# A change to a kernel

A Trainium2 kernel in raw Bass. Each change is traced through the code before it is run; then its result is given, and at the end why.

## The inputs

From the reference program:

~~~python
D_MODEL = 1024
BATCH = 1
SEQ = 256
DEPTH = 2
N_A_LAYERS = DEPTH // 2
N_B_LAYERS = DEPTH - N_A_LAYERS
CONV_WIDTH = 3
D_FF = 2816
N_HEADS = 8
QK_NOPE_DIM = 128
QK_ROPE_DIM = 64
V_HEAD_DIM = 128
Q_LORA_RANK = 512
KV_LORA_RANK = 256
ROPE_THETA = 10000.0
RMS_EPS = 1e-6
Q_BLOCK = 128
DEPTH_2 = 1
GRID_W = 64
CTX_LEN = 256
N_MIXERS = 3
EPS = 1e-6
D_FF_2 = 4 * D_MODEL
N_DIRS = 2
GLA_HEADS = 4
GLA_DK = D_MODEL // 2
GLA_DV = D_MODEL
GLA_HK = GLA_DK // GLA_HEADS
GLA_HV = GLA_DV // GLA_HEADS
GLA_IN = 2 * GLA_DK + 2 * GLA_DV
GLA_GATE_RANK = 16
GLA_TAU = 16.0
GLA_CHUNK = 64
MLSTM_HEADS = 4
MLSTM_INNER = 2 * D_MODEL
MLSTM_HD = MLSTM_INNER // MLSTM_HEADS
MLSTM_QKV_BLOCK = 4
MLSTM_N_BLOCKS = MLSTM_INNER // MLSTM_QKV_BLOCK
MLSTM_CONV = 4
MLSTM_CHUNK = 64
POOL_WINDOWS = (2, 4, 8, 16)
POOL_GROUP = D_MODEL // len(POOL_WINDOWS)
_drawn_inputs = setup_inputs
def setup_inputs(seed=0):
    out = dict(first_inputs(seed))
    for name, value in second_inputs(seed + 1).items():
        if name != "x":
            out[name + "_2"] = value
    return out
def setup_inputs(seed=0):
    import zlib
    import numpy as np
    out = dict(_drawn_inputs(seed))
    spreads = {}
    factors = {'b_mix_norm': 8.0,
     'b_q_norm': 8.0,
     'kv_in_norm': 8.0,
     'kv_norm': 8.0,
     'ffn_norm': 3.268,
     'final_norm': 2.715,
     'ada_b_2': 3.254,
     'norm1_g_2': 6.989,
     'norm2_g_2': 19.681,
     'gla_b_a_2': 6.241,
     'gla_g_head_2': 8.0,
     'final_g_2': 7.732}
    for name, (base, spread) in spreads.items():
        noise = np.random.default_rng([zlib.crc32(name.encode()), seed]).standard_normal(out[name].shape)
        drawn = base * np.exp(spread * noise) if base else spread * noise
        out[name] = jnp.asarray(drawn.astype(out[name].dtype))
    for name, factor in factors.items():
        out[name] = (out[name] * factor).astype(out[name].dtype)
    return out
~~~

## The kernel

This version passes the check below. Parts that the changes do not touch are left out, as marked.

~~~python
from contextlib import ExitStack, contextmanager
import numpy as np
import concourse.bass as bass
from concourse import mybir
F32 = mybir.dt.float32
F32R = mybir.dt.float32r
ALU = mybir.AluOpType
ACT = mybir.ActivationFunctionType
AX = mybir.AxisListType
P = 128
T = 256
D = 1024
DC = D // P
FF = 2816
FC = FF // P
HEADS = 8
HP = HEADS // 2
# ... lines 18 to 23 left out
QK_SCALE = (128 + 64) ** -0.5
GLA_SCALE = 128 ** -0.5
INV_TAU = 1.0 / 16.0
RING = 4
LEAD = 3
BLK = 8
LATE = 4
SIDE = 4
OUT_PARTS = ((0, 4), (4, 6), (6, 8))
# ... lines 33 to 51 stand in the diff
    late = iter([*range(2 * DC, 3 * DC), *range(4 * DC, 5 * DC)])
    for u, n in ((8, 1), (12, 1), (16, 1), (20, 1), (29, 1), (33, 1), (34, 1), (35, 1), (36, 1), (37, 1), (38, 2), (39, 2),
                 (40, 2)):
        after[PHASE_AT["ctx_gate"] + u] = [next(late) for _ in range(n)]
    for j in range(8):
        after[PHASE_AT["mlp_up"] + LEAD + 4 * j + 3] = [5 * DC + j]
# ... lines 58 to 64 left out
POS = [p for p, (kind, _) in enumerate(ORDER) if kind == "w"]
SIDE_TILES = [*range(DC, 2 * DC), *range(3 * DC, 4 * DC)]
# ... lines 67 to 72 stand in the diff
                  ("b_gate", 8), ("b_ada", 48), ("conv_mix", 3 * DC),
                  ("conv0", 3 * 2 * FC), ("conv1", 3 * 2 * FC)]:
    VEC[_name] = sum(n for _, n in VEC.values()), _n
NVEC = sum(n for _, n in VEC.values())
CST = {}
for _name, _n in [("ones", P), ("eps", P), ("ident", P), ("mask_f", 4 * P), ("mask_b", 2 * P),
                  ("sums_f", 3 * P), ("sums_b", 3 * P), ("halves", 4), ("all_but_bias", 1)]:
# ... lines 80 to 86 stand in the diff
    def __init__(self, eng):
# ... lines 88 to 101 left out
    def sig(self, ins, sem, by=1):
        self.n[sem.name] = self.n.get(sem.name, 0) + by
        ins.then_inc(sem, by)
# ... lines 105 to 108 left out
    def loop(self, times, per):
# ... lines 110 to 113 left out
        for name in {*self.n, *self.per}:
            k = self.n.get(name, 0) - self.start.get(name, 0)
            assert k == self.per.get(name, 0), (name, k, self.per.get(name, 0))
            self.n[name] = self.start.get(name, 0) + k * times
        self.i, self.per = None, {}
def at(t, k):
    return t[:, k * T:(k + 1) * T] if isinstance(k, int) else t[:, bass.ds(k * T, T)]
def ctx_chunks(beside, m):
    return [k for k in range(DC) if max(k - 1, 0) == m] if beside else []
def program(nc, stream, xT, ctxT, vec, cst, rot, wa2, crow, out):
    ctx = ExitStack()
    def sb(name, cols, dt=F32, stack=ctx, rows=P):
        return stack.enter_context(nc.sbuf_tensor(name, [rows, cols], dt))
    with ctx:
# ... lines 128 to 133 left out
        wa2s = sb("wa2s", D, rows=GATE_ROWS)
        wa2r = sb("wa2r", D, F32R, rows=GATE_ROWS)
        t1 = sb("t1", T, F32R, rows=GATE_ROWS)
# ... lines 137 to 148 left out
        xhi = sb("xhi", DC * T, F32R, stage)
        xlo = sb("xlo", DC * T, F32R, stage)
# ... lines 151 to 156 left out
        yhi = sb("yhi", FC * T, F32R, stage)
        ylo = sb("ylo", FC * T, F32R, stage)
# ... lines 159 to 176 left out
        qr = sb("qr", HP * T, F32, stage)
        kn = sb("kn", HEADS * T, F32, stage)
        kr = sb("kr", 2 * T, F32, stage)
# ... lines 180 to 195 left out
        rt = sb("rt", 4 * T, F32, stage)
# ... lines 197 to 236 left out
        ps = [ctx.enter_context(nc.psum_tensor(f"ps{i}", [P, 512], F32)) for i in range(8)]
# ... lines 238 to 241 left out
        def ev(name):
            if name not in named:
                named[name] = ctx.enter_context(nc.semaphore(name))
            return named[name]
# ... lines 246 to 250 left out
        pe_units = ev("pe_units")
        tile_read = ev("tile_read")
        xhi_ready = ev("xhi_ready")
        x_ready = ev("x_ready")
# ... lines 255 to 274 left out
        def rot_of(name):
            return rt_tab[:, ROT[name][0]:ROT[name][0] + ROT[name][1]]
# ... lines 277 to 281 left out
        def _(sp):
# ... lines 283 to 288 left out
            half = DC * T // 2
            sp.dma_start(vt[:, :], vec).then_inc(ev("gains"), 16)
            sp.dma_start(h[:, 0:half], xT[:, 0:half]).then_inc(ev("x_loaded0"), 16)
            load(0)
            sp.dma_start(h[:, half:], xT[:, half:]).then_inc(ev("x_loaded1"), 16)
# ... lines 294 to 308 left out
            sp.dma_start(rt_tab[:, :], rot).then_inc(ev("tables_late"), 16)
# ... lines 310 to 320 left out
            for name in ("down0", "down1"):
                first = POS[PHASE_AT[name]] // RING * RING
                with sp.Fori(0, (first - done) // RING) as g:
                    load_group(g * RING + done, g * RING + done - RING)
                done = -(-POS[PHASE_AT[name] + 3 * DC] // RING) * RING
# ... lines 326 to 330 left out
            for n, (first, last) in enumerate(OUT_PARTS):
                sp.wait_ge(ev("out_chunk"), n + 1)
                sp.dma_start(out[:, first * T:last * T], h[:, first * T:last * T]).then_inc(ev("stored"), 16)
# ... lines 334 to 339 stand in the diff
                pool.memset(unused, 0.0).then_inc(ev("zeros"), 1)
        @block.tensor
        def _(pe):
# ... lines 343 to 345 left out
            def tile_free(n, lag):
                if c.i is not None:
                    pe.wait_ge(tile_read, c.i * tiles_per[0] + (n - lag + 1))
                elif n - lag + 1 > 0:
                    pe.wait_ge(tile_read, n - lag + 1)
            def slot_of_next_unit():
# ... lines 352 to 354 left out
                if per and u >= PHASE_AT["mlp_down"]:
# ... lines 356 to 359 left out
            def units(n, K, hi, lo, sizes=(BLK,), lag=RING, chunks=None, then=None, after=0, final=None, both=None):
                blk, begin = 0, 0
                if chunks is not None and then is None:
                    pair = [slot_of_next_unit() for _ in range(2)]
                    for j in range(2):
                        tile_free(tile[0] + j, lag)
                    for k in range(K):
                        c.take(chunks)
                        for j, slot in enumerate(pair):
                            dst = ps[(tile[0] + j) % lag][:, 0:T]
                            w = slice(slot * D + k * P, slot * D + (k + 1) * P)
                            pe.matmul(dst, whi[:, w], at(hi, k), start=(k == 0), stop=False)
                            pe.matmul(dst, whi[:, w], at(lo, k), start=False, stop=False)
                            last = pe.matmul(dst, wlo[:, w], at(hi, k), start=False, stop=(k == K - 1))
                            if k == K - 1:
                                c.sig(last, pe_units)
                    blk, begin = 2 * K, 2
                for j in range(begin, n):
                    slot = slot_of_next_unit()
                    for b in range(sizes[j % len(sizes)]):
                        t, k = tile[0] + blk // K, blk % K
                        if k == 0:
                            tile_free(t, lag)
                        dst = ps[t % lag][:, 0:T]
                        w = slice(slot * D + b * P, slot * D + (b + 1) * P)
                        if chunks is not None and j == 0 and begin == 0:
                            c.take(chunks)
                        if final is not None and k >= K - LATE and (k == K - 1 or blk < K):
                            pe.wait_ge(y_ready, final - (K - 1 - k))
                        if both is None:
                            pe.matmul(dst, whi[:, w], at(hi, k), start=(k == 0), stop=False)
                            pe.matmul(dst, whi[:, w], at(lo, k), start=False, stop=False)
                        else:
                            halves = both[:, :].rearrange("p (s n) -> p s n", s=2)[:, :, k * T:(k + 1) * T]
                            pe.matmul(ps[t % lag][:, 0:2 * T], whi[:, w], halves, start=(k == 0), stop=False)
                        last = pe.matmul(dst, wlo[:, w], at(hi, k), start=False, stop=(k == K - 1))
                        blk += 1
                    c.sig(last, pe_units)
                    if then is not None and j == after:
                        then()
                tile[0] += blk // K
            def looped(times, n, K, hi, lo, sizes=(BLK,), lag=RING, final=None, both=None):
                t = tile[0]
                tiles_per[0] = sum(sizes[j % len(sizes)] for j in range(n)) // K
                with c.loop(times, {"unit": n, pe_units: n}):
                    units(n, K, hi, lo, sizes, lag, final=final, both=both)
                tile[0] = t + times * tiles_per[0]
            def moving(parts, hi, lo, between={}, n_tiles=4, banks=(0, 1, 2, 3)):
                for j, unit in enumerate(parts):
                    slot = slot_of_next_unit()
                    for half, (k, pair, first, final) in enumerate(unit):
                        w = slice(slot * D + half * 512, slot * D + (half + 1) * 512)
                        for tk in range(2):
                            t = tile[0] + 2 * pair + tk
                            dst = ps[banks[t % RING]][:, :]
                            tok = slice(k * T + tk * P, k * T + (tk + 1) * P)
# ... lines 416 to 420 left out
                    c.sig(last, pe_units)
# ... lines 422 to 426 left out
            def stat_of(pieces, width=T):
                c.n["root_ready"] = c.n.get("stat_ready", 0)
                c.again(root_ready)
                for k, piece in enumerate(pieces):
                    last = pe.matmul(STAT[:, 0:width], ones, piece, start=(k == 0), stop=(k == len(pieces) - 1))
                c.sig(last, stat_ready)
            def stat():
                c.take(ssum_ready, 8)
                stat_of([ssum[:, 0:T]])
            def column_stat_of(pieces):
                c.n["root_ready"] = c.n.get("stat_ready", 0)
                c.again(root_ready)
                for tk in range(2):
                    for k, piece in enumerate(pieces):
# ... lines 441 to 456 left out
            units(3 * DC, DC, xhi, xlo, chunks=x_ready, then=first_stat, after=1)
            units(DC, DC, yhi, ylo, chunks=y_ready)
            units(4, DC, xhi, xlo, chunks=x_ready, then=stat)
            looped(FC // 2 - 1, 4, DC, xhi, xlo)
# ... lines 461 to 477 stand in the diff
                slot = slot_of_next_unit()
# ... lines 479 to 486 stand in the diff
                        pe.matmul(dst, whi[:, w], at(chi, k), start=(k == 0), stop=False)
                        pe.matmul(dst, whi[:, w], at(clo, k), start=False, stop=False)
                        last = pe.matmul(dst, wlo[:, w], at(chi, k), start=False, stop=(k == RQ - 1))
# ... lines 490 to 500 stand in the diff
                    keys = (q + 1) * P
                    pe.matmul(o, qn[:, hd * T + q * P:hd * T + (q + 1) * P], kn[:, hd * T:hd * T + keys],
                              start=(q == 0), stop=False)
                    pe.matmul(o, qr[:, hd // 2 * T + q * P:hd // 2 * T + (q + 1) * P],
                              kr[:, hd % 2 * T:hd % 2 * T + keys], start=False, stop=False)
# ... lines 506 to 513 left out
                    last = pe.transpose(ps[5 + hd % 2][:, s * P:(s + 1) * P], sm[:, o:o + P], ident)
                last.then_inc(ev("turned"), 1)
# ... lines 516 to 521 stand in the diff
                pe.matmul(o[:, 0:T], vv[:, hd * P:(hd + 1) * P], pt[:, p0:p0 + T], start=True, stop=False)
                pe.matmul(o[:, P:T], vv[:, D + hd * P:D + (hd + 1) * P], pt[:, p0 + T:p0 + 3 * P], start=False, stop=True)\
                    .then_inc(ev("head_out"), 1)
            pair = []
            def out_chunk(k):
                if k == 0:
                    pair.extend(slot_of_next_unit() for _ in range(2))
                c.take(x_ready)
                for j, slot in enumerate(pair):
                    dst = ps[j][:, 0:T]
                    w = slice(slot * D + k * P, slot * D + (k + 1) * P)
                    pe.matmul(dst, whi[:, w], at(ohi, k), start=(k == 0), stop=False)
                    pe.matmul(dst, whi[:, w], at(olo, k), start=False, stop=False)
                    last = pe.matmul(dst, wlo[:, w], at(ohi, k), start=False, stop=(k == HEADS - 1))
# ... lines 536 to 555 stand in the diff
                    if hd + 2 < HEADS:
# ... lines 557 to 559 left out
            out_chunk(6)
            pe.wait_ge(ev("ctx_summed"), 2)
            stat_of([csq_c[:, 0:T], csq_c[:, T:2 * T]])
            out_chunk(7)
            tile[0] += 2
            units(DC - 2, DC, ohi, olo)
            units(4, DC, xhi, xlo, chunks=x_ready, then=stat)
            looped(FC // 2 - 1, 4, DC, xhi, xlo)
            c.take(y_ready, FC - LATE)
            c.n["y_ready"] += LATE
            looped(2, 12, FC, yhi, ylo, (8, 8, 6), final=c.n["y_ready"])
# ... lines 571 to 619 left out
            units(1, DC, zhi, zlo)
# ... lines 621 to 629 left out
            units(2, DC, xhi, xlo, chunks=x_ready)
            units(2, DC, xhi, xlo)
# ... lines 632 to 706 left out
            pe.wait_ge(ev("zeros"), 2)
# ... lines 708 to 747 left out
        def _(act):
# ... lines 749 to 751 left out
            def hi(n=1):
                for _ in range(n):
                    u = c.n.get("hi_ready", 0)
                    if u >= UNITS:
                        return
                    s = u % RING
                    pos, step = c.position(u, c.per.get("hi_ready", 0))
                    r = pos % RING
                    assert step % RING == 0
                    landed = 16 * (pos // RING + 1)
                    if step:
                        landed = c.i * (16 * step // RING) + landed
                    act.wait_ge(raw_ready[r], landed)
                    if u >= RING:
                        act.wait_ge(pe_units, c.value(hi_ready, 1 - RING))
                    c.sig(act.activation(whi[:, s * D:(s + 1) * D], raw[:, r * D:(r + 1) * D], ACT.Copy), hi_ready)
# ... lines 768 to 815 left out
            def resid(units_per, gain, gained=None, beside_ctx=False, ahead=0, last_square=None):
# ... lines 817 to 819 left out
                def four(i):
                    for m in range(4):
# ... lines 822 to 829 left out
                        if gain:
                            c.sig(act.activation(at(xhi, i * 4 + m), at(h, i * 4 + m), ACT.Copy,
# ... lines 832 to 848 left out
            def first_half(n):
                act.wait_ge(ev(f"x_loaded{n}"), 16)
                for k in range(4 * n, 4 * n + 4):
                    c.sig(act.activation(at(xhi, k), at(h, k), ACT.Copy, scale=col("g_mix0", k)), xhi_ready)
            def first_squares(n):
                half = slice(n * 4 * T, (n + 1) * 4 * T)
                act.activation(x_sq[:, half], h[:, half], ACT.Square).then_inc(ev("x_squares"), 1)
# ... lines 856 to 883 left out
            c.n["tile_read"] = 3 * DC
# ... lines 885 to 898 left out
            hi()
# ... lines 900 to 906 stand in the diff
            act.activation(khi[:, :], kf[:, :], ACT.Copy).then_inc(ev("khi_ready"), 1)
# ... lines 908 to 916 left out
            act.wait_ge(pe_units, PHASE_AT["uq"])
            for n in range(2):
                for tk in range(2):
# ... lines 920 to 930 stand in the diff
                act.wait_ge(ev("negmax"), hd + 1)
# ... lines 932 to 946 left out
            def ctx_square(b):
                half = slice(b * D, (b + 1) * D)
                act.activation(csq_c[:, half], c32[:, half], ACT.Square).then_inc(ev("ctx_squares"), 1)
            heads_out(0)
            act.wait_ge(ev("tables_late"), 32)
            act.activation(eye_r[:, :], ident, ACT.Copy).then_inc(ev("mask_parts"), 1)
            act.activation(mask_r[:, :], rot_of("mask_s"), ACT.Copy).then_inc(ev("mask_parts"), 1)
            hi()
            act.wait_ge(ev("ctx_loaded"), 16)
            ctx_square(0)
# ... lines 957 to 980 stand in the diff
                    head_hi(hd - 1)
                if hd == HEADS - 2:
                    act.activation(spare[:, 0:1], ones[:, 0:1], ACT.Sqrt)
            head_hi(HEADS - 1)
            sqrt_stat(D)
            c.n["tile_read"] += 8 + 4
# ... lines 987 to 998 left out
            tile = [sum(n for n in (3 * DC, DC, 2 * FC, DC, 4, 4, 8, 4, DC, 2 * FC, DC))]
            c.n["pe_units"] = PHASE_AT["ctx_gate"]
            def result(n_units, width=T):
                if n_units:
                    c.take(pe_units, n_units)
# ... lines 1004 to 1010 left out
            def gate_parts(n, d):
# ... lines 1012 to 1015 left out
                for b in range(2):
                    half = slice(b * 512, (b + 1) * 512)
                    act.activation(za[d][:, half], ps[5 + b][:, :], ACT.Abs).then_inc(ev("gate_abs"), 1)
                    last = act.activation(zm[d][:, half], ps[5 + b][:, :], ACT.Relu, scale=-1.0)
# ... lines 1020 to 1047 left out
            def queries(m):
# ... lines 1049 to 1051 left out
            def state_out(d):
                act.wait_ge(ev("state_out"), d + 1)
                for half in range(2):
                    last = act.activation(state[:, d * D + half * 512:d * D + (half + 1) * 512],
                                          ps[STATE_BANKS[d][half]][:, :], ACT.Copy)
# ... lines 1057 to 1191 left out
        def _(dve):
            c = Counts(dve)
            tile = [0]
            def lo(n=1):
                for _ in range(n):
                    u = c.n.get("unit", 0)
                    if u >= UNITS:
                        return
                    w = slice(u % RING * D, (u % RING + 1) * D)
                    pos = c.n.get("slots_done", 0)
                    assert ORDER[pos] == ("w", u)
                    r = slice(pos % RING * D, (pos % RING + 1) * D)
                    c.take(hi_ready)
                    c.sig(dve.tensor_tensor(wlo[:, w], raw[:, r], whi[:, w], ALU.subtract), slots_done)
                    c.n["unit"] = u + 1
            def link(ins):
                c.sig(ins, seq_dve)
                c.again(seq_dve)
# ... lines 1210 to 1287 left out
            def dot():
                ada_dot(ORDER[c.n["slots_done"]][1])
            def lo_and_dots(n):
                for _ in range(n):
                    lo()
                    while ORDER[c.n["slots_done"]][0] == "a":
                        dot()
# ... lines 1295 to 1330 left out
            def resid(units_per, gain, gate=None, gained=False, ada_from=None, ada_ctx=True, beside_ctx=False, ada_ms=(0, 1, 2, 3),
# ... lines 1332 to 1344 left out
                def four(i):
# ... lines 1346 to 1362 left out
                    for m in range(4):
# ... lines 1364 to 1372 left out
                        if gate is None:
                            ins = dve.tensor_tensor(hm, r, hm, ALU.add)
                        else:
                            ins = dve.scalar_tensor_tensor(out=hm, in0=r, scalar=mod[:, bass.ds(i * 4 + (gate + m), 1)],
# ... lines 1377 to 1412 left out
            for width, n in ((4 * T, 1), (2 * T, 2)):
                dve.tensor_tensor(x_sq[:, 0:width], x_sq[:, 0:width], x_sq[:, width:2 * width], ALU.add)\
# ... lines 1415 to 1420 left out
            for i in range(2):
# ... lines 1422 to 1425 left out
                for j in range(4):
# ... lines 1427 to 1440 left out
                    link(tap_zero(j, vt_col(w)))
# ... lines 1442 to 1453 left out
            def latent_lo(first, last):
                for k in range(first, last):
                    c.take(xhi_ready)
                    c.sig(dve.scalar_tensor_tensor(out=at(olo, k), in0=at(h, k), scalar=col("g_mix1", k),
                                                   in1=at(ohi, k), op0=ALU.mult, op1=ALU.subtract), x_ready)
            def latent_out(dst):
                c.sig(dve.tensor_tensor(dst, result(1), rstd[:, :], ALU.mult), tile_read)
# ... lines 1461 to 1463 left out
            latent_out(at(kf, 0))
            latent_out(at(kf, 1))
            lo()
            latent_lo(4, 6)
# ... lines 1468 to 1481 stand in the diff
            reciprocal_root(rk)
# ... lines 1483 to 1486 left out
            latent_out(at(cf, 2))
            dve.wait_ge(ev("khi_ready"), 1)
            dve.tensor_tensor(klo[:, :], kf[:, :], khi[:, :], ALU.subtract).then_inc(ev("kv_latent"), 1)
# ... lines 1490 to 1495 stand in the diff
            keys(0)
# ... lines 1497 to 1505 left out
            dve.tensor_tensor(clo[:, :], cf[:, :], chi[:, :], ALU.subtract).then_inc(ev("q_latent"), 1)
# ... lines 1507 to 1520 stand in the diff
                dve.tensor_reduce(mx[:, m0:m0 + 1], bank[:, 0:P], AX.X, ALU.max, negate=True)
                dve.tensor_reduce(mx[:, m0 + 1:m0 + 2], bank[:, P:3 * P], AX.X, ALU.max, negate=True)\
                    .then_inc(ev("negmax"), 1)
            def weigh(hd):
                s0, m0 = hd % 3 * 3 * P, hd % 3 * 8
                dve.wait_ge(ev("exps"), hd + 1)
                link(dve.reciprocal(mx[:, m0 + 6:m0 + 8], mx[:, m0 + 4:m0 + 6]))
# ... lines 1528 to 1530 left out
            def head_lo(hd):
                c.take(xhi_ready)
                c.sig(dve.tensor_tensor(at(olo, hd), ps[4 + hd % 2 * 3][:, 0:T], at(ohi, hd), ALU.subtract), x_ready)
            def ctx_sum(n):
                width = D >> n
                dve.wait_ge(ev("ctx_squares") if n == 0 else ev("ctx_summed"), 2 if n == 0 else n)
# ... lines 1537 to 1554 stand in the diff
            head_lo(0)
            for hd in range(3, HEADS):
                weigh(hd)
                if hd + 1 < HEADS:
                    maxima(hd + 1)
# ... lines 1560 to 1566 stand in the diff
            ctx_sum(0)
            head_lo(HEADS - 2)
            ctx_sum(1)
            head_lo(HEADS - 1)
            c.n["pe_units"] = PHASE_AT["attn_out"]
# ... lines 1572 to 1583 left out
            link(dve.memset(pads, 0.0))
            ffn_up("conv1")
            resid(3, None, gained=True, ada_from=3 * DC, ada_ctx=False, beside_ctx=True, ada_ms=(0, 0, 1, 1))
            def modulated(src, g0, s0, lo_dst, units_after=(), factor=rstd[:, :]):
                for k in range(DC + 2):
# ... lines 1589 to 1591 left out
                    if k >= 2:
                        c.take(xhi_ready)
                        c.sig(dve.scalar_tensor_tensor(out=at(lo_dst, k - 2), in0=at(a32, k - 2),
                                                       scalar=mod[:, s0 + k - 2:s0 + k - 1],
                                                       in1=at(xhi if lo_dst is xlo else zhi, k - 2), op0=ALU.add,
                                                       op1=ALU.subtract), x_ready)
# ... lines 1598 to 1601 left out
            def softplus(n, d):
                i = 2 * n + d
                dve.wait_ge(ev("gate_ln"), i + 1)
                dve.tensor_tensor(zm[d][:, :], zm[d][:, :], za[d][:, :], ALU.add).then_inc(ev("softplus"), 1)
# ... lines 1606 to 1609 left out
            def decayed(d, units_between):
# ... lines 1611 to 1613 left out
                used = slice(CH * d, CH * (1 + d))
# ... lines 1615 to 1618 left out
                link(times(near, near, by_head(gq)))
# ... lines 1620 to 1622 left out
                link(times(edge[1], edge[1], by_head(second)[:, :, P:T]))
                lo_and_dots(units_between)
# ... lines 1625 to 1641 left out
            link(dve.tensor_tensor(gmod[:, 0:DC], gmod[:, 0:DC], vt[:, g:g + DC], ALU.mult))
# ... lines 1643 to 1648 left out
            def final_norm(k):
                ins = dve.scalar_tensor_tensor(out=at(h, k), in0=at(h, k), scalar=col("g_fin1", k), in1=first_rstd,
# ... lines 1651 to 1653 left out
            ctx_keys_at = c.n["tile_read"] + 3
# ... lines 1655 to 1687 left out
            def head_product(hd):
                dve.wait_ge(ev("gla_squares"), hd + 1)
                dve.wait_ge(tile_read, r_tiles + 2 * hd + 2)
                for vc in range(2):
                    k = 2 * hd + vc
                    ins = dve.scalar_tensor_tensor(out=at(rsil, k), in0=ps[5 + hd % 3][:, vc * T:(vc + 1) * T],
# ... lines 1694 to 1707 left out
            r_tiles = c.n["tile_read"] + 1 + 2 + 1 + GH + GH + 4 + 4
# ... lines 1709 to 1717 left out
            lo_and_dots(1)
            lo()
            gla_mask(3)
            c.n["pe_units"] = PHASE_AT["gla_out"]
            tiles_here = 1 + 2 + 1 + GH + GH + 4 + 4 + DC
            tile[0] += tiles_here
            c.n["tile_read"] += tiles_here
# ... lines 1725 to 1732 left out
            modulated(h, DC, 3 * DC, xlo, factor=RSTD)
# ... lines 1734 to 1750 left out
            c.n["pe_units"] += MC
            clear_sum()
            def mlp_down(first, last=False):
                for m in range(2):
                    lo(4)
                    c.take(pe_units, 4)
                    hm = at(h, first + m)
                    for half in range(2):
                        ins = dve.scalar_tensor_tensor(out=hm, in0=ps[m][:, half * T:(half + 1) * T],
                                                       scalar=mod[:, 5 * DC + first + m:5 * DC + first + m + 1]
                                                       if isinstance(first, int) else mod[:, bass.ds(first + (5 * DC + m), 1)],
                                                       in1=hm, op0=ALU.mult, op1=ALU.add)
                        if half == 0:
                            link(ins)
# ... lines 1765 to 1767 left out
            with c.loop(DC // 2 - 1, {hi_ready: 8, "unit": 8, slots_done: 8, pe_units: 8, tile_read: 2, sq_ready: 2,
# ... lines 1769 to 1772 left out
            for first, last in OUT_PARTS:
# ... lines 1774 to 1776 left out
                dve.tensor_tensor(part, part, factor, ALU.mult).then_inc(ev("out_chunk"), 1)
def columns(v, n):
    return v.reshape(n, P).T
def feature_major(x):
    return x.T.reshape(DC, P, T).transpose(1, 0, 2).reshape(P, DC * T)
def tiles(w, order=None, pad=0):
    K, M = w.shape[0] // P, w.shape[1] // P
    b = w.reshape(K, P, M, P).transpose(2, 0, 1, 3)
    if order is not None:
        b = b[order]
    if pad:
        b = np.concatenate([b, np.zeros((M, pad, P, P), w.dtype)], 1)
    return b.reshape(-1, P, P)
def wide(w):
    K, M = w.shape[0] // P, w.shape[1] // 512
    return w.reshape(K, P, M, 4, P).transpose(2, 0, 3, 1, 4).reshape(-1, P, P)
def lay_out(a):
    gu = np.stack([np.arange(FC), FC + np.arange(FC)], 1).reshape(-1)
# ... lines 1795 to 1807 stand in the diff
    parts = [
        tiles(a["a_w_in"][0], chb), tiles(a["a_w_out"][0]),
        tiles(a["ffn_w_up"][0], gu), tiles(a["ffn_w_down"][0], pad=2),
# ... lines 1811 to 1818 stand in the diff
        tiles(a["gla_w_o_2"][0]), tiles(a["mlp_w1_2"][0]), tiles(a["mlp_w2_2"][0]),
    ]
    blocks = np.concatenate(parts)
    weights = blocks.reshape(UNITS, BLK, P, P).transpose(0, 2, 1, 3).reshape(UNITS, P, D)
    ada = a["ada_w_2"][0].T.reshape(ADA_TILES, P, D)
    stream = np.stack([weights[n] if kind == "w" else ada[n] for kind, n in [*ORDER, *(("a", t) for t in SIDE_TILES)]])
    def conv(w, order):
        n = w.shape[1] // P
        return w.reshape(3, n, P)[:, order].transpose(2, 1, 0).reshape(P, 3 * n)
    vec = np.concatenate([
# ... lines 1829 to 1831 left out
        columns(a["norm2_g_2"][0], 8), columns(a["final_g_2"], 8), columns(a["gla_g_head_2"][0].reshape(-1), 8),
        columns(a["gla_b_a_2"][0].reshape(-1), 8), columns(a["ada_b_2"][0], 48), conv(a["a_conv"][0], np.arange(DC)), conv(a["ffn_conv"][0], gu),
        conv(a["ffn_conv"][1], gu)], 1)
    row, colm = np.arange(P)[:, None], np.arange(P)[None, :]
    one = np.ones((P, P), np.float32)
    hidden = np.where(colm <= row, 0.0, -1e30)
    upper, lower = (row <= colm) * one, (row >= colm) * one
    eye, half = np.eye(P), P // 2
    late = (row >= half) * one
    from_middle = upper * late - (lower - eye) * (1 - late) * (colm < half)
    to_middle = (lower * (1 - late)) * (colm < half) - (upper - eye) * late
    cst = np.concatenate([one, np.float32(EPS) * one, eye, upper, one, one, upper, lower, lower,
                          lower - eye, from_middle, upper, lower, to_middle, upper - eye,
# ... lines 1845 to 1855 stand in the diff
        wa2[row:row + 16, 0:512], wa2[row + 16:row + 32, 512:1024] = w2[0], w2[1]
    wa2[96:98] = a["gla_b_a_2"][0].reshape(-1)
    crow = np.broadcast_to(np.concatenate([a["c_2"][0], a["c_ctx_2"]])[None, :], (P, 2 * D))
    return {"stream": stream, "xT": feature_major(a["x"][0]), "ctxT": feature_major(a["ctx_2"][0]), "vec": vec,
            "cst": cst, "rot": rotary, "wa2": wa2, "crow": crow}
def kernel(**inputs):
    import concourse.bacc as bacc
    from concourse.bass_utils import run_bass_kernel_spmd
    arrays = {k: np.ascontiguousarray(v) for k, v in lay_out({k: np.asarray(v) for k, v in inputs.items()}).items()}
# ... lines 1865 to 1869 left out
    return got.reshape(P, DC, T).transpose(1, 0, 2).reshape(D, T).T.reshape(1, T, D)
~~~

## The check

Each version is built for the chip and then run in the instruction-level simulator with its race detector on. The run must end, and the outputs must be finite and agree with the reference within bounds. A version can fail by a data race, a semaphore race, a deadlock, NaN or inf, wrong values, a read of memory that it has not written, or a refusal by the build. The simulator fills memory that was never written with NaN and refuses most reads of bytes that still belong to an earlier tile.

## Change 1, to the kernel above

~~~diff
--- before.py
+++ after.py
@@ -33,19 +33,19 @@
 WARM = 12
 TABLES_AT = 12
 GATE_ROWS = 3 * 32 + 2
-PHASES = [("mix_in", 3 * DC), ("mix_out", DC), ("up0", 2 * FC), ("down0", 3 * DC), ("dkv", 4), ("dq", 4),
-          ("ukv", 4), ("uq", 8), ("attn_out", DC), ("up1", 2 * FC), ("down1", 3 * DC),
+PHASES = [("mix_in", 3 * DC), ("mix_out", DC), ("up0", 2 * FC), ("down0", 3 * DC), ("dkv", 3), ("dq", 4),
+          ("ukv", 4), ("uq", 6), ("attn_out", DC), ("up1", 2 * FC), ("down1", 3 * DC),
           ("ctx_gate", 1), ("ctx_k", 4), ("gate", 1), ("gla_q", 4), ("gla_k", 4), ("gla_v", 8), ("ctx_v", 8),
           ("gla_r", 8), ("gla_out", DC), ("mlp_up", MC), ("mlp_down", MC)]
 UNITS = sum(n for _, n in PHASES)
 ADA_TILES = 6 * DC
 PHASE_AT = {name: sum(n for _, n in PHASES[:i]) for i, (name, _) in enumerate(PHASES)}
-assert PHASE_AT["up0"] % RING == 0 and PHASE_AT["up1"] % RING == 0 and LEAD == RING - 1
+assert PHASE_AT["up0"] % RING == 0 and LEAD == RING - 1
 def stream_order():
     after = {}
     for j in range(DC):
         after[LEAD + 3 * j + 2] = [j]
-    for u, n in ((PHASE_AT["uq"] + 6, 1), (PHASE_AT["uq"] + 7, 1), (PHASE_AT["attn_out"], 1), (PHASE_AT["attn_out"] + 1, 1),
+    for u, n in ((PHASE_AT["uq"] + 4, 1), (PHASE_AT["uq"] + 5, 1), (PHASE_AT["attn_out"], 1), (PHASE_AT["attn_out"] + 1, 1),
                  (PHASE_AT["attn_out"] + 2, 4)):
         first = sum(len(t) for v, t in after.items() if PHASE_AT["uq"] <= v < u)
         after[u] = list(range(first, first + n))
@@ -67,6 +67,7 @@
 SIDE_BEHIND = {PHASE_AT["down0"] + u: s for s, u in enumerate((0, 2, 4, 6, 10, 13, 16, 18))}
 SIDE_BEHIND |= {PHASE_AT["down1"] + u: DC + s for s, u in enumerate((1, 2, 4, 5, 11, 12, 14, 15))}
 assert sorted([n for kind, n in ORDER if kind == "a"] + SIDE_TILES) == sorted([*range(ADA_TILES), *range(DC)])
+HEAD_UNITS, ROTARY_UNITS = (0, 2, 3, 5), (1, 4)
 VEC = {}
 for _name, _n in [("g_mix0", 8), ("g_ffn0", 8), ("g_kvin", 8), ("g_mix1", 8), ("g_q", 4), ("g_kv", 2),
                   ("g_ffn1", 8), ("g_fin1", 8), ("g_n1", 8), ("g_n2", 8), ("g_fin2", 8), ("g_head", 8),
@@ -80,7 +81,7 @@
     CST[_name] = sum(n for _, n in CST.values()), _n
 NCST = sum(n for _, n in CST.values())
 ROT = {}
-for _name, _n in [("mask_s", 2 * P), ("cos_q", T), ("sin_q", T), ("cos_a", T), ("sin_a", T), ("cos_b", T), ("sin_b", T)]:
+for _name, _n in [("mask_s", 2 * P), ("cos_q", T), ("sin_q", T), ("cos_k", T), ("sin_k", T), ("swap", P)]:
     ROT[_name] = sum(n for _, n in ROT.values()), _n
 NROT = sum(n for _, n in ROT.values())
 class Counts:
@@ -334,6 +335,9 @@
             sp.wait_ge(ev("stored"), 16 * len(OUT_PARTS))
         @block.gpsimd
         def _(pool):
+            pool.wait_ge(pe_units, PHASE_AT["dkv"])
+            pool.memset(kr[P // 2:P, 0:T], 0.0).then_inc(ev("key_zeros"), 1)
+            pool.memset(kr[0:P // 2, T:2 * T], 0.0).then_inc(ev("key_zeros"), 1)
             pool.wait_ge(ev("first_stat"), 1)
             for d in range(2):
                 unused = kz[d][:, :].rearrange("p (n t) -> p n t", t=P)[:, :, CH * (1 - d):CH * (2 - d)]
@@ -461,17 +465,21 @@
             c.take(y_ready, FC - LATE)
             c.n["y_ready"] += LATE
             looped(2, 12, FC, yhi, ylo, (8, 8, 6), final=c.n["y_ready"])
-            units(4, DC, xhi, xlo, chunks=x_ready, then=stat)
+            units(3, DC, xhi, xlo, chunks=x_ready, then=stat)
+            tile[0] += 1
             def kv_stat():
                 pe.wait_ge(ev("kv_squares"), 1)
                 stat_of([at(ksq, k) for k in range(RK)])
             units(4, DC, ohi, olo, chunks=x_ready, then=kv_stat, after=1)
+            pe.wait_ge(ev("key_products"), 1)
+            pe.matmul(ps[7][:, 0:T], rot_of("swap"), at(rt, 3), start=True, stop=True).then_inc(ev("key_swapped"), 1)
             pe.wait_ge(ev("kv_latent"), 1)
             units(1, RK, khi, klo)
             pe.wait_ge(ev("q_squares"), 1)
             stat_of([at(csq, k) for k in range(RQ)])
             units(1, RK, khi, klo)
             assert tile[0] % RING == 0
+            pe.wait_ge(ev("key_sums"), 2)
             moving([[(k, n, k == 0, k == RK - 1) for n in range(2)] for k in range(RK)], khi, klo, banks=VALUE_BANKS)
             pe.wait_ge(ev("q_latent"), 1)
             def query_unit(n):
@@ -479,8 +487,10 @@
                 for j in range(2):
                     if n == 0:
                         pe.wait_ge(tile_read, tile[0] - 2 * RING + j + 1)
+                    elif n in (2, 5):
+                        pe.wait_ge(ev("rotary_read"), 4 * (n // 5) + 2 * (j + 1))
                     else:
-                        pe.wait_ge(ev("rotary_read") if n % 2 == 0 else ev("heads_read"), (n - 1) // 2 * 2 + j + 1)
+                        pe.wait_ge(ev("heads_read"), 2 * (n // 2 if n == 1 else n - 2) + j + 1)
                     for k in range(RQ):
                         dst = ps[j][:, 0:T]
                         w = slice(slot * D + (j * RQ + k) * P, slot * D + (j * RQ + k + 1) * P)
@@ -490,11 +500,15 @@
                     if j == 0:
                         last.then_inc(ev("query_half"), 1)
                 c.sig(last, pe_units)
+            def swap(g):
+                pe.wait_ge(ev("rotary_read"), 4 * (g + 1))
+                pe.matmul(ps[4][:, 0:2 * T], rot_of("swap"), rt[:, 0:2 * T], start=True, stop=True)\
+                    .then_inc(ev("swapped"), 1)
             def scores(hd):
                 if hd >= 2:
                     pe.wait_ge(ev("exps"), hd - 1)
                 pe.wait_ge(ev("heads_read"), hd + 1)
-                pe.wait_ge(ev("queries"), hd // 2 + 1)
+                pe.wait_ge(ev("queries"), hd // 4 + 1)
                 bank = ps[2 + hd % 2]
                 for q in range(2):
                     o = bank[:, q * P:q * P + (q + 1) * P]
@@ -516,6 +530,8 @@
             x_before = c.n["x_ready"]
             def values(hd):
                 pe.wait_ge(ev("turned_read"), hd + 1)
+                if hd == 0:
+                    pe.wait_ge(ev("queries"), 2)
                 if hd >= 2:
                     pe.wait_ge(x_ready, x_before + hd - 1)
                 o, p0 = ps[4 + hd % 2 * 3], hd % 2 * 3 * P
@@ -536,20 +552,23 @@
                     if k == HEADS - 1:
                         c.sig(last, pe_units)
             assert tile[0] % RING == 0
-            for n in range(4):
+            for n in range(3):
                 query_unit(n)
+            swap(0)
+            query_unit(3)
             pe.wait_ge(tile_read, tile[0])
             pe.wait_ge(ev("mask_parts"), 2)
             scores(0)
             scores(1)
             for hd in range(HEADS + 1):
-                if hd < 4:
-                    query_unit(4 + hd)
-                elif hd == 4:
-                    pe.wait_ge(ev("rotary_read"), HEADS)
-                    out_chunk(0)
-                    out_chunk(1)
-                else:
+                if hd == 0:
+                    query_unit(4)
+                elif hd == 1:
+                    swap(1)
+                    query_unit(5)
+                elif hd >= 3:
+                    if hd == 3:
+                        pe.wait_ge(ev("heads_read"), HEADS)
                     out_chunk(hd - 3)
                 if hd < HEADS:
                     turn(hd)
@@ -900,7 +919,7 @@
             latent_hi(6, 8)
             c.take(tile_read, 2)
             act.activation(ksq[:, :], kf[:, :], ACT.Square).then_inc(ev("kv_squares"), 1)
-            hi(2)
+            hi()
             sqrt_stat(RK * P)
             hi()
             act.wait_ge(ev("kv_normed"), 1)
@@ -920,11 +939,12 @@
                     act.activation(vv[:, tk * D + n * 512:tk * D + (n + 1) * 512], ps[VALUE_BANKS[2 * n + tk]][:, :], ACT.Copy)                        .then_inc(tile_read, 1)
             hi()
             def heads_out(p):
+                n = HEAD_UNITS[p]
                 for j in range(2):
                     if j == 0:
-                        act.wait_ge(ev("query_half"), 2 * p + 1)
+                        act.wait_ge(ev("query_half"), n + 1)
                     else:
-                        act.wait_ge(pe_units, PHASE_AT["uq"] + 2 * p + 1)
+                        act.wait_ge(pe_units, PHASE_AT["uq"] + n + 1)
                     act.activation(at(qn, 2 * p + j), ps[j][:, 0:T], ACT.Copy, scale=QK_SCALE)\
                         .then_inc(ev("heads_read"), 1)
             def exps(hd):
@@ -957,24 +977,22 @@
             hi()
             ctx_square(1)
             heads_out(1)
-            hi()
             for half in range(2):
                 act.activation(t1[96:GATE_ROWS, half * P:(half + 1) * P], ones[96:GATE_ROWS, :], ACT.Copy)
             act.activation(wa2r[:, :], wa2s[:, :], ACT.Copy, scale=cst_of("all_but_bias")[0:GATE_ROWS, :])\
                 .then_inc(ev("gate_weights"), 1)
             hi()
+            heads_out(2)
             exps(0)
             exps(1)
             for hd in range(HEADS):
-                if hd in (0, 2):
-                    heads_out(2 + hd // 2)
+                if hd == 2:
+                    heads_out(3)
                 turned_out(hd)
                 if hd in (0, 1, 2):
                     hi()
                 if hd >= 3:
                     head_hi(hd - 1)
-                if hd == 5:
-                    hi()
                 if hd + 2 < HEADS:
                     exps(hd + 2)
                 if hd in (1, 2):
@@ -1468,14 +1486,11 @@
             lo()
             latent_out(at(rt, 0))
             latent_lo(6, 8)
-            latent_out(at(rt, 1))
-            lo()
             dve.wait_ge(ev("tables_late"), 32)
             c.again(tile_read)
-            for half, names in enumerate((("cos_a", "sin_a"), ("cos_b", "sin_b"))):
-                dve.tensor_tensor(at(rt, 2), at(rt, 0), rot_of(names[0]), ALU.mult)
-                link(dve.tensor_tensor(at(rt, 3), at(rt, 1), rot_of(names[1]), ALU.mult))
-                link(dve.tensor_tensor(at(kr, half), at(rt, 2), at(rt, 3), ALU.add))
+            dve.tensor_tensor(at(rt, 3), at(rt, 0), rot_of("sin_k"), ALU.mult).then_inc(ev("key_products"), 1)
+            tile[0] += 1
+            c.sig(dve.tensor_tensor(at(rt, 2), at(rt, 0), rot_of("cos_k"), ALU.mult), tile_read)
             latent_out(at(cf, 0))
             latent_out(at(cf, 1))
             lo()
@@ -1490,6 +1505,12 @@
             lo()
             latent_out(at(cf, 3))
             lo(2)
+            dve.wait_ge(ev("key_zeros"), 2)
+            dve.wait_ge(ev("key_swapped"), 1)
+            for half in range(2):
+                rows = slice(half * P // 2, (half + 1) * P // 2)
+                dve.tensor_tensor(kr[rows, half * T:(half + 1) * T], rt[rows, 2 * T:3 * T], ps[7][rows, 0:T], ALU.add)\
+                    .then_inc(ev("key_sums"), 1)
             def keys(u):
                 for m in range(4):
                     c.sig(dve.tensor_copy(at(kn, 4 * u + m), result(m == 0)), tile_read)
@@ -1507,14 +1528,21 @@
             lo()
             tile[0] += 4
             c.n["tile_read"] += 4
-            def rotary(p):
-                dve.wait_ge(ev("query_half"), 2 * p + 2)
-                dve.tensor_tensor(at(rt, 2), ps[0][:, 0:T], rot_of("cos_q"), ALU.mult).then_inc(ev("rotary_read"), 1)
-                dve.wait_ge(pe_units, PHASE_AT["uq"] + 2 * p + 2)
-                dve.tensor_tensor(at(rt, 3), ps[1][:, 0:T], rot_of("sin_q"), ALU.mult).then_inc(ev("rotary_read"), 1)
-                dve.wait_ge(ev("rotary_read"), 2 * p + 2)
-                dve.tensor_tensor(at(qr, p), at(rt, 2), at(rt, 3), ALU.add).then_inc(ev("queries"), 1)
-                dve.wait_ge(ev("queries"), p + 1)
+            def rotary_products(g):
+                n = ROTARY_UNITS[g]
+                for j in range(2):
+                    if j == 0:
+                        dve.wait_ge(ev("query_half"), n + 1)
+                    else:
+                        dve.wait_ge(pe_units, PHASE_AT["uq"] + n + 1)
+                    for k, name in ((0, "sin_q"), (2, "cos_q")):
+                        dve.tensor_tensor(at(rt, j + k), ps[j][:, 0:T], rot_of(name), ALU.mult)\
+                            .then_inc(ev("rotary_read"), 1)
+            def rotary_sums(g):
+                dve.wait_ge(ev("swapped"), g + 1)
+                dve.wait_ge(ev("rotary_read"), 4 * (g + 1))
+                dve.tensor_tensor(qr[:, 2 * g * T:2 * (g + 1) * T], rt[:, 2 * T:4 * T], ps[4][:, 0:2 * T], ALU.add)\
+                    .then_inc(ev("queries"), 1)
             def maxima(hd):
                 m0, bank = hd % 3 * 8, ps[2 + hd % 2]
                 dve.wait_ge(ev("scores"), hd + 1)
@@ -1537,18 +1565,19 @@
                 dve.tensor_tensor(csq_c[:, 0:width], csq_c[:, 0:width], csq_c[:, width:2 * width], ALU.add)\
                     .then_inc(ev("ctx_summed"), 1)
             lo()
-            rotary(0)
-            lo(2)
-            rotary(1)
+            rotary_products(0)
+            lo()
+            rotary_sums(0)
+            dot()
             maxima(0)
             lo_and_dots(1)
             maxima(1)
             weigh(0)
             weigh(1)
+            rotary_products(1)
             lo_and_dots(1)
             maxima(2)
-            lo_and_dots(1)
-            rotary(2)
+            rotary_sums(1)
             weigh(2)
             maxima(3)
             lo_and_dots(1)
@@ -1560,7 +1589,6 @@
                 head_lo(hd - 2)
                 if hd == 3:
                     lo()
-                    rotary(3)
                 if hd < HEADS - 1:
                     dot()
             lo()
@@ -1795,13 +1823,12 @@
     chb = np.stack([DC + np.arange(DC), 2 * DC + np.arange(DC), np.arange(DC)], 1).reshape(-1)
     dkv = a["w_dkv"]
     rot = dkv[:, 256:320]
-    swap = np.concatenate([rot[:, 32:], rot[:, :32]], 1)
-    dkv = np.concatenate([dkv[:, :256], rot, rot, swap, swap], 1)
+    dkv = np.concatenate([dkv[:, :256], rot, rot], 1)
     ukv = a["w_ukv"].reshape(256, HEADS, 2, P)
     uq = a["b_w_uq"][0].reshape(512, HEADS, 192)
     qrot = uq[:, :, 128:]
-    qswap = np.concatenate([qrot[..., 32:], qrot[..., :32]], -1)
-    q_pairs = np.stack([qrot.reshape(512, HP, P), qswap.reshape(512, HP, P)], 2).reshape(512, 2 * HP * P)
+    q_heads = tiles(np.ascontiguousarray(uq[:, :, :128]).reshape(512, D)).reshape(HP, BLK, P, P)
+    q_rot = tiles(np.ascontiguousarray(qrot).reshape(512, HP * P)).reshape(HP // 2, BLK, P, P)
     win = a["gla_w_in_2"][0]
     gla = {"q": win[:, 0:512], "k": win[:, 512:1024], "v": win[:, 1024:2048], "r": win[:, 2048:3072]}
     wa1 = np.concatenate([*a["gla_w_a1_2"][0]] * 3 + [np.zeros((D, 32), win.dtype)], 1)
@@ -1811,8 +1838,7 @@
         tiles(dkv), tiles(a["b_w_dq"][0]),
         tiles(np.ascontiguousarray(ukv[:, :, 0]).reshape(256, D)),
         ukv[:, :, 1].reshape(2, P, 8, P).transpose(0, 2, 1, 3).reshape(-1, P, P),
-        np.stack([tiles(np.ascontiguousarray(uq[:, :, :128]).reshape(512, D)).reshape(HP, BLK, P, P),
-                  tiles(q_pairs).reshape(HP, BLK, P, P)], 1).reshape(-1, P, P),
+        np.concatenate([q_heads[0], q_rot[0], q_heads[1], q_heads[2], q_rot[1], q_heads[3]]),
         tiles(a["b_w_o"][0]), tiles(a["ffn_w_up"][1], gu), tiles(a["ffn_w_down"][1], pad=2),
         tiles(wa1), wide(gla["k"]), tiles(wa1), tiles(gla["q"]), tiles(gla["k"]), wide(gla["v"]), wide(gla["v"]),
         tiles(gla["r"]),
@@ -1845,11 +1871,10 @@
                           (1 - late)[:, 0:1], one[:, 0:1], late[:, 0:1], one[:, 0:1], one[:, 0:1] - eye[:, 96:97]], 1).astype(np.float32)
     inv = (1.0 / (np.float32(10000.0) ** (np.arange(0, 64, 2, dtype=np.float32) / np.float32(64)))).astype(np.float32)
     ang = (np.arange(T, dtype=np.float32)[None, :] * inv[:, None]).astype(np.float32)
-    cos = np.concatenate([np.cos(ang)] * 2)
-    sin = np.concatenate([-np.sin(ang), np.sin(ang)])
-    none = np.zeros((64, T), np.float32)
-    rotary = np.concatenate([hidden, hidden] + [np.concatenate(p) for p in (
-        (cos * QK_SCALE, cos * QK_SCALE), (sin * QK_SCALE, sin * QK_SCALE), (cos, none), (sin, none), (none, cos), (none, sin))], 1).astype(np.float32)
+    cos = np.concatenate([np.cos(ang)] * 4)
+    sin = np.concatenate([np.sin(ang), -np.sin(ang)] * 2)
+    swap = np.eye(P).reshape(2, 2, P // 4, P)[:, ::-1].reshape(P, P)
+    rotary = np.concatenate([hidden, hidden, cos * QK_SCALE, sin * QK_SCALE, cos, sin, swap], 1).astype(np.float32)
     w2 = a["gla_w_a2_2"][0]
     wa2 = np.zeros((GATE_ROWS, D), w2.dtype)
     for row in (0, 32, 64):
~~~

### Trace

1. Hunks in order.
 - Phases: dkv 4→3, uq 8→6; the `up1 % RING` assert goes; ada tiles now follow `uq+4` and `uq+5`.
 - `HEAD_UNITS`, `ROTARY_UNITS`; ROT gets cos_k, sin_k and swap.
 - gpsimd zeroes halves of `kr` (`key_zeros`).
 - PE: 3 dkv units plus a skipped tile; key swap into ps[7] (`key_products`, `key_swapped`, `key_sums`); new query_unit waits; `swap` into ps[4]; scores and values wait on `queries`; new loop order.
 - ACT: `hi(2)`→`hi()`, heads_out by unit, two more `hi()` removed, heads_out(2) before the loop.
 - DVE: rotary split into products and sums; three `lo` removed.
 - Host: weight order, signs, swap matrix.

2. Unit numbers: dkv 100, dq 103, ukv 107, uq 111, attn_out (ao) 117, up1 125, down1 169. up1 is 1 mod 4, but its loop steps 4 units and down1's steps 12, so the `u % RING` slots stay constant per trip. The SP code rounds with `// RING * RING`: POS of down1 is 169+16 = 185, so first = 184, and POS[193] = 209 gives done = 212. These printed lines tolerate the shift.

3. Host values. The products are x·[sin, -sin]; the swap of 32-row blocks gives -x[i+32]·sin in the low half and x[i-32]·sin in the high half, which is the rotation. ROT columns: 256 + 4·256 + 128 = 1408, matching the concatenation. dkv has 384 columns, 24 blocks, 3 units. q_rot has 16 blocks, 2 units; chunk 2g+j lands in `qr` column block 2g+j, as scores reads it. Values hold.

4. Key path. kr[64:128, 0:T] and kr[0:64, T:2T] come from gpsimd, the other halves from DVE after `key_zeros` 2, and PE waits `key_sums` 2 before any score. Is rt block 2 ordered before the sums? Its `tile_read` is the fourth of the group; the fourth dq tile waits `n - lag + 1`, that count, and `latent_out(at(cf, 3))` waits for that dq unit. That closes it. The swap operands are fp32 in SBUF and the output is 256 fp32 columns in one bank. The definition lines of STAT and VALUE_BANKS are left out, but `stat_of([csq_c...])` runs before `head_lo(7)` has to have read ps[7], so STAT is another bank.

5. Query banks ps[0], ps[1]. Unit 1 waits heads_read 1, 2; unit 2 rotary_read 2, 4; unit 3 heads_read 3, 4; unit 4 heads_read 5, 6; unit 5 rotary_read 6, 8; out_chunk(0) heads_read 8. Each is the reader of the previous unit. `swap(1)` overwrites ps[4] after `queries` 1 (scores waited for it), and values(0) waits `queries` 2. No bank is overwritten early here.

6. `lo` and the stream. `lo` asserts `ORDER[pos] == ("w", u)`. The DVE's `lo()` at hd 3 is followed by exactly four `dot()` calls (hd 3 to 6), so it must be ao+2, the unit with four ada tiles. Going back: the `lo_and_dots(1)` after maxima(3) is ao+1, the one after rotary_products(1) is ao, the one after maxima(0) is uq+5, and the `lo()` between products and sums is uq+4 with its separate `dot()`. Consistent; no assert fires. Positions: uq+4 at 123, a 124, uq+5 at 125, a 126, ao at 127, a 128, ao+1 at 129, a 130, ao+2 at 131, a 132 to 135, ao+3 at 136.

7. `hi` numbering on ACT. The old calls were: one after the mask copies, one before ctx_square(1), one after heads_out(1), one before exps(0), then hd 0, 1, 2 and 5: eight calls. In the passing version the DVE's hd 3 `lo` of ao+2 needs that unit's hi by hd 2: a hi at hd 5 would be too late, since ACT reaches hd 5 only through later weigh calls. If the hd 2 call had been ao+3, the test in step 9 would apply to the old code too. So the old first call was uq+4, the hd 2 call ao+2 and the hd 5 call ao+3. Before that point the change drops one hi and one dkv unit, so the first call is still uq+4.

8. New ACT calls: after masks uq+4; before ctx_square(1) uq+5; before heads_out(2) ao; hd 0 ao+1; hd 1 ao+2; hd 2 ao+3. Early trips: ao needs position 123 freed (`lo()` of uq+4, done) and pe_units uq+3; ao+1 needs 125 freed, done after maxima(0); ao+2 at hd 1 needs 127 freed, done before maxima(2). PE units 3 and 4 get their weights and heads_read, unit 5 its weights and rotary_read, and rotary_sums(1) gets swap(1). These trips proceed.

9. The hd 2 call. Can hi(ao+3) finish where it now stands? It runs `act.wait_ge(raw_ready[r], landed)` with pos = 136, r = 0, landed = 16·35. Raw slot 0 holds position 132, the first of the four ada tiles, until a DVE `dot()` has consumed it; a load of 136 before that would overwrite the tile. So hi(ao+3) needs the dot at hd 3. The load's wait line is left out, but the ring has four slots and 132 and 136 share one.

10. The DVE at hd 3: `weigh(3)`, `maxima(4)`, `head_lo(hd - 2)` = head_lo(1), then `lo()`, then `dot()`. weigh(3) needs exps 4, given at ACT hd 1; maxima(4) needs scores(4), which PE can issue. head_lo(1) begins `c.take(xhi_ready)`, the increment from head_hi(1). On ACT the hd 2 order is heads_out(3), turned_out(2), `hi()`, exps(4), then `if hd in (1, 2): head_hi(hd - 1)` = head_hi(1). ACT stands in `hi()` before head_hi(1).

11. The cycle: ACT hi(ao+3) waits for the load of 136; the load waits for dot 132; the DVE dot waits behind head_lo(1); head_lo(1) waits for head_hi(1), which is behind hi(ao+3) on ACT. Could another dot free 132 sooner? The last earlier one is 130, after `maxima(3)`. Could the load be in another slot? No: the position is fixed by ORDER and 136 - 4 = 132. The old code made this call at hd 5, after head_hi(4), when dot 132 was long past. Each queue runs in order, so the cycle stands on every schedule.

12. Weighing. The arithmetic, layouts, PSUM reuse and kr zeros close on printed waits. Removing the hi after heads_out(1) and the hi at hd 5, while keeping those at hd 0 to 2, moves hi(ao+3) ahead of head_hi(1), and that wait cannot be met. The forecast is that the run stops with ACT, DVE, SP and PE all waiting.

Verdict before the run: it deadlocks (chance of passing: 6 in 100).

### Result

The version deadlocked.

~~~text
DeadlockException: Deadlock detected!
simulate(): machine quiescent with 31 timeline(s) still parked — deadlock:
  core 0 I-2406: parked on SemWait { wait: SyncWait { sync_type: semaphore, id: 114, ant_name: Some("x_ready"), wait_mode: sem_ge_imm, wait_value: Some(34), wait_reg: None }, receive_overhead_ns: 29 }
  core 0 I-411: parked on SemWait { wait: SyncWait { sync_type: semaphore, id: 138, ant_name: Some("first_stat"), wait_mode: sem_ge_imm, wait_value: Some(1), wait_reg: None }, receive_overhead_ns: 35 }
  core 0 I-6178: parked on SemWait { wait: SyncWait { sync_type: semaphore, id: 100, ant_name: Some("raw_ready0"), wait_mode: sem_ge_imm, wait_value: Some(560), wait_reg: None }, receive_overhead_ns: 4 }
  core 0 I-8402: parked on SemWait { wait: SyncWait { sync_type: semaphore, id: 113, ant_name: Some("xhi_ready"), wait_mode: sem_ge_imm, wait_value: Some(34), wait_reg: None }, receive_overhead_ns: 7 }
[cut]
~~~

## Why change 1 failed

Another version passed the same check. Against the failing version:

~~~diff
--- before.py
+++ after.py
@@ -989,10 +989,12 @@
                 if hd == 2:
                     heads_out(3)
                 turned_out(hd)
-                if hd in (0, 1, 2):
+                if hd in (0, 1):
                     hi()
                 if hd >= 3:
                     head_hi(hd - 1)
+                if hd == 5:
+                    hi()
                 if hd + 2 < HEADS:
                     exps(hd + 2)
                 if hd in (1, 2):
~~~

The rule comes from the code: each queue runs in order, and a ring slot is reloaded only after its earlier tile is consumed. Dropping the `hi()` calls after `heads_out(1)` and at `hd == 5`, while keeping `if hd in (0, 1, 2)`, makes the hd 2 call convert attn_out unit 3. Its stream position is 136 (unit 120 plus 16 ada tiles), so it waits `raw_ready[0]` for 16·35 = 560, as the message shows.

Slot 0 still holds the ada tile at position 132, freed by the first `dot()` at DVE hd 3. That dot stands behind `head_lo(1)`, parked on `xhi_ready` 34. The increment is `head_hi(1)`, which follows `hi()` on ACT at hd 2. PE on `x_ready` 34 and gpsimd on `first_stat` are likely downstream. The SP line that guards the reload is not printed, and its parked entry is cut.

In the passing kernel hd 2 converted attn_out unit 2, and unit 3 came at hd 5. The repair, `if hd in (0, 1):` with `hi()` back at `hd == 5`, asks for unit 3 only after `head_hi(1)` to `head_hi(4)`: a cure. The same in-order waits would hang a chip; not run there.

The trace in hindsight. Steps 9 to 11 decided it: position 136, `landed = 16·35`, and dot 132 behind `head_lo(1)`. One aside in step 11 is false: in the old code's stream the first of the four ada tiles was at position 135, not 132 (attn_out unit 2 at 134, unit 3 at 139); its dot was still past by hd 5, so the conclusion stands. Step 9 rested on a left-out load wait, which it said; the parked 560 on `raw_ready0` supports it. The message confirms the unit numbering of steps 6 to 8 at that point and the ACT and DVE sides of the cycle. The repaired version passing settles in the simulator the doubts of steps 2 to 5 about the `up1` shift, the rotary signs, ps[0], ps[1], ps[4], ps[7] and the `kr` zeros.

To carry over. When a change drops units from a weight stream and with them some conversion calls, number which unit each remaining call handles and check that the slot it needs is freed by work not queued behind a later instruction of the same engine.
